# A change to a kernel

A Trainium2 kernel in raw Bass. Each change is traced through the code before it is run; then its result is given, and at the end why.

## The inputs

From the reference program:

~~~python
D_MODEL = 2048
BATCH = 1
SEQ = 256
DEPTH = 2
RET_HEAD_DIM = 256
RET_HEADS = (D_MODEL // 2) // RET_HEAD_DIM
RET_WIDTH = RET_HEADS * RET_HEAD_DIM
RET_CHUNK = 128
POOL_WINDOWS = (2, 4, 8, 16)
POOL_WIDTH = D_MODEL - RET_WIDTH
POOL_GROUP = POOL_WIDTH // len(POOL_WINDOWS)
EVEN_IN = 4 * RET_WIDTH + POOL_WIDTH
ATTN_HEAD_DIM = 64
ATTN_Q_HEADS = D_MODEL // ATTN_HEAD_DIM
ATTN_KV_HEADS = ATTN_Q_HEADS // 8
ATTN_GROUP = ATTN_Q_HEADS // ATTN_KV_HEADS
ATTN_Q_WIDTH = ATTN_Q_HEADS * ATTN_HEAD_DIM
ATTN_KV_WIDTH = ATTN_KV_HEADS * ATTN_HEAD_DIM
ODD_IN = ATTN_Q_WIDTH + 2 * ATTN_KV_WIDTH
WINDOW = 128
ATTN_BLOCK = 128
D_FF = 5632
CONV_WIDTH = 3
N_EVEN = (DEPTH + 1) // 2
N_ODD = DEPTH // 2
DEEPNORM_ALPHA = (2 * DEPTH) ** 0.25
DEEPNORM_BETA = (8 * DEPTH) ** -0.25
LN_EPS = 1e-5
kernel_name = 'hybrid_retention_pool_swa_sink_convffn'
_drawn_inputs = setup_inputs
def setup_inputs(seed: int = 0) -> dict:
    key = jax.random.key(seed)
    ks = jax.random.split(key, 16)
    def nrm(k, shape, scale):
        return jax.random.normal(k, shape, jnp.float32) * scale
    return {
        'x': nrm(ks[0], (BATCH, SEQ, D_MODEL), 1.0),
        'ln_gain': 1.0 + nrm(ks[1], (DEPTH, 2, D_MODEL), 0.02),
        'ln_bias': nrm(ks[2], (DEPTH, 2, D_MODEL), 0.02),
        'even_w_in': nrm(ks[3], (N_EVEN, D_MODEL, EVEN_IN), D_MODEL ** -0.5),
        'pool_w': nrm(ks[4], (N_EVEN, len(POOL_WINDOWS), POOL_GROUP, POOL_GROUP), POOL_GROUP ** -0.5),
        'pool_scale': 1.0 + nrm(ks[5], (N_EVEN, POOL_WIDTH), 0.1),
        'even_w_out': nrm(ks[6], (N_EVEN, D_MODEL, D_MODEL), DEEPNORM_BETA * D_MODEL ** -0.5),
        'attn_w_qkv': nrm(ks[7], (N_ODD, D_MODEL, ODD_IN), D_MODEL ** -0.5),
        'attn_b_qkv': nrm(ks[8], (N_ODD, ODD_IN), 0.02),
        'attn_sinks': nrm(ks[9], (N_ODD, ATTN_Q_HEADS), 0.5),
        'attn_w_out': nrm(ks[10], (N_ODD, ATTN_Q_WIDTH, D_MODEL), DEEPNORM_BETA * ATTN_Q_WIDTH ** -0.5),
        'ffn_w_in': nrm(ks[11], (DEPTH, D_MODEL, 2 * D_FF), D_MODEL ** -0.5),
        'ffn_conv_w': nrm(ks[12], (DEPTH, CONV_WIDTH, 2 * D_FF), CONV_WIDTH ** -0.5),
        'ffn_conv_b': nrm(ks[13], (DEPTH, 2 * D_FF), 0.02),
        'ffn_w_out': nrm(ks[14], (DEPTH, D_FF, D_MODEL), DEEPNORM_BETA * D_FF ** -0.5),
    }
def setup_inputs(seed=0):
    import zlib
    import numpy as np
    out = dict(_drawn_inputs(seed))
    spreads = {}
    factors = {'attn_b_qkv': 8.0, 'attn_sinks': 5.103, 'ffn_conv_b': 6.075}
    for name, (base, spread) in spreads.items():
        noise = np.random.default_rng([zlib.crc32(name.encode()), seed]).standard_normal(out[name].shape)
        drawn = base * np.exp(spread * noise) if base else spread * noise
        out[name] = jnp.asarray(drawn.astype(out[name].dtype))
    for name, factor in factors.items():
        out[name] = (out[name] * factor).astype(out[name].dtype)
    return out
~~~

## The kernel

This version passes the check below. Parts that the changes do not touch are left out, as marked.

~~~python
from contextlib import ExitStack
import numpy as np
import concourse.bass as bass
from concourse import mybir
F32 = mybir.dt.float32
F32R = mybir.dt.float32r
ALU = mybir.AluOpType
ACT = mybir.ActivationFunctionType
AX_X = mybir.AxisListType.X
P = 128
SEQ, D = 256, 2048
TOK = SEQ // P
KT = D // P
COLS = 512
GK = 4
KG = KT // GK
NCH = D // COLS
D_FF = 5632
FC = D_FF // COLS
# ... lines 20 to 33 left out
U_BANKS = {6: (0, 1, 2, 3), 7: (6, 7, 2, 3)}
U_HALVES = {6: (1, 0), 7: (0, 1)}
ARENA = 14864
FRONT = 8720
RING = 6
HI_LEAD, LO_LEAD = 4, 3
EVEN_COLS = [0, 512, 1024, 1536, 2048, 2560, 4096, 4608, 3072, 3584]
EVEN_OUT_KG = [2, 3, 0, 1]
ODD_COLS = [2048, 0, 512, 1024, 1536]
ODD_OUT_ORDER = [(0, 0), (1, 0), (0, 1), (1, 1), (0, 2), (1, 2), (2, 0), (2, 1), (0, 3), (1, 3), (2, 2), (2, 3)] + \
                [(3, kg) for kg in range(KG)]
ODD_OUT_BANKS = [0, 2, 4, 0]
ODD_OUT_ENDS = {9: 0, 10: 1, 12: 2}
S_EVEN_IN = 0
S_EVEN_OUT = S_EVEN_IN + len(EVEN_COLS) * KG
S_FFN0 = S_EVEN_OUT + NCH * KG
DUOS = FC // 2
PRODUCTS = 7
G_AT, V_AT, Q_AT, C_AT = [0] * FC, [0] * FC, [0] * DUOS, [0] * DUOS
FFN_GROUPS = 0
def place(table, i, n):
    global FFN_GROUPS
    table[i] = FFN_GROUPS
    FFN_GROUPS += n
for chunk in (0, 1):
    place(G_AT, chunk, KG)
    place(V_AT, chunk, KG)
for duo in range(DUOS):
    place(G_AT, 2 * duo + 2, KG)
    place(V_AT, 2 * duo + 2, KG)
    place(Q_AT, duo, PRODUCTS)
    if 2 * duo + 3 < FC:
        place(G_AT, 2 * duo + 3, KG)
        place(V_AT, 2 * duo + 3, KG)
    place(C_AT, duo, KG)
TAIL_AT = FFN_GROUPS
FFN_GROUPS += NCH
S_ODD_IN = S_FFN0 + FFN_GROUPS
S_ODD_OUT = S_ODD_IN + len(ODD_COLS) * KG
# ... lines 73 to 79 stand in the diff
        for l in range(2) for p in range(DUOS) for i, n in SUM_COUNTS.items()}
SLOT_OF = [s for s in range(S_END) if s not in SUMS or SUMS[s][0] == SUM_24]
LOAD_OF = {s: i for i, s in enumerate(SLOT_OF)}
FORMS = 8
X_11, X_21, D_3, X_12, X_22, D_1, D_2, D_4 = range(FORMS)
FORM_AT = {X_12: 0, X_22: 1, D_1: 2, D_2: 3, D_3: 4, D_4: 5}
READS = 9
FILL_X, FILL_RET, FILL_LN0, FILL_LN1, FILL_ATT, FILL_LN2 = 0, 8, 12, 20, 28, 36
FILL_LN = [FILL_LN0, FILL_LN1, FILL_LN2]
ATT_FILLS = 8
ATT_FILL_AT = {-7: [0], -5: [1], 0: [2, 3], 1: [4], 3: [5], 5: [6], 7: [7]}
FIRST_STEPS = [(0, 6), (0, 0), (0, 7), (0, 1), (0, 5), (0, 2), (0, 3), (1, 4), (1, 0), (1, 5), (1, 1), (1, 2), (1, 3),
               (2, 0), (2, 1), (2, 4), (2, 5), (2, 2), (2, 3), (3, 0), (3, 1), (3, 2), (3, 3), (3, 4), (3, 5)]
ENDS = 3
END_TURNS = {6: 0, 8: 1, 11: 2}
HALVES_BY = [1, 4, 5, 8]
def fill_bank(n):
    return 4 + n % 4
def turns(n):
    return n - ATT_FILLS if n >= FILL_LN2 else n
TP_EVEN = 0
TP_FFN0 = TP_EVEN + 12
TP_ODD = TP_FFN0 + 4 * FC
TP_FFN1 = TP_ODD + 1 + KT // 2
TP_FFN = [TP_FFN0, TP_FFN1]
RET_AT = 24
PARAMS_AT = 19
POOL_AT = 32
ATT_AT = S_ODD_IN + 2 * KG
BURSTS = PAIRS + 3
class Count:
    def __init__(self):
        self.n = 0
def build_trunk(nc, x, ln_gain, ln_bias, even_w_in, pool_w, pool_scale, even_w_out, attn_w_qkv, attn_b_qkv,
                attn_sinks, attn_w_out, ffn_w_in, ffn_conv_w, ffn_conv_b, ffn_w_out,
                decay, pool_taps, distance, out):
    tiled = lambda w: w.rearrange("(t p) n -> p t n", p=P)
    w_even_in, w_even_out = tiled(even_w_in[0]), tiled(even_w_out[0])
    w_qkv, w_att_out = tiled(attn_w_qkv[0]), tiled(attn_w_out[0])
    w_ffn_in = [tiled(ffn_w_in[l]) for l in range(2)]
    w_ffn_out = [tiled(ffn_w_out[l]) for l in range(2)]
    x_t = x[0].rearrange("(a p) d -> p a d", p=P)
    out_t = out[0].rearrange("(a p) d -> p a d", p=P)
    with ExitStack() as ctx:
        sb = lambda name, shape, dt=F32: ctx.enter_context(nc.sbuf_tensor(name, shape, dt))
        sem = lambda name: ctx.enter_context(nc.semaphore(name))
        xres = sb("xres", [P, TOK, D])
        T = sb("T", [P, KT, 2 * SEQ], F32R)
        with nc.sbuf_tensor("w_lo", [P, RING, GK, COLS], F32R) as w_lo:
            pass
        raw = sb("raw", [P, RING, GK, COLS])
        w_hi = sb("w_hi", [P, RING, GK, COLS], F32R)
        with nc.sbuf_tensor("pw", [P, 4, 2, 256], F32) as pw:
            pass
        gT = sb("gT", [P, TPC, 2 * SEQ], F32R)
        ident = sb("ident", [P, P])
        taps = sb("taps", [P, 8, FT])
        qk_bias = sb("qk_bias", [P, 18])
        p_scale = sb("p_scale", [P, 8])
        stats = sb("stats", [P, TOK, NCH + 1, 6])
        mean_var = sb("mean_var", [P, TOK, 2])
        rstd = sb("rstd", [P, TOK])
        shift = sb("shift", [P, 1])
        last_rstd = sb("last_rstd", [P, 1])
# ... lines 144 to 155 stand in the diff
            a = arena[:, used_words[0]:used_words[0] + n]
            used_words[0] += n
            assert used_words[0] <= ARENA, used_words[0]
            names = "abcd"[:len(shape)]
            if len(shape) > 1:
                a = a.rearrange(f"p ({' '.join(names)}) -> p {' '.join(names)}",
                                **{c: s for c, s in zip(names, shape)})
            return a
        qT = take(8, SEQ)
        kT = take(8, SEQ)
        v_nat = take(TOK, RW)
        uT = take(8, HALO + SEQ)
        y_nat = take(TOK, RW)
        rows = y_nat[:, 0].rearrange("p (t n) -> p t n", n=P)
        rows2 = y_nat[:, 1].rearrange("p (t n) -> p t n", n=P)
        prow, prow2 = rows[0:FT], rows2[0:18]
        probs = take(2, 3 * P)
        sums = [arena[:, used_words[0]:used_words[0] + 4 * (HALO + SEQ)].rearrange("p (a b) -> p a b", a=4)]
        dec = take(RH, 3 * P)
        sums.insert(0, take(4, HALO + SEQ))
        counts = take(4, HALO)
        pooledT = qT
        poolT = kT
        silu_g = v_nat
        r_stats = sb("r_stats", [P, TOK * RH, 6])
        r_mv = sb("r_mv", [P, TOK * RH, 2])
        r_std = sb("r_std", [P, TOK * RH, 1])
        used_words[0] = 0
        aqT = take(KT, SEQ)
        akT = take(KVH, SEQ)
        oT = take(KT, SEQ)
        av = take(TOK, KVH * AD)
        S = take(2, 2, 3 * P)
        PT = take(2, 3 * P)
        dist = take(3 * P)
        v_bias = take(KVH * AD)
        m_pair, nm, es, rs, rinv = (sb(f"att{i}", [P, PAIRS, 2, 2]) for i in range(5))
        neg_sink = sb("neg_sink", [P, AH, 2])
        sink_row = sb("sink_row", [P, AH])
        used_words[0] = 0
        lnp = take(2, D)
        half = sb("half", [P, 2, 2, SEQ])
# ... lines 198 to 211 left out
        hi_ready = sem("hi_ready")
        lo_ready = sem("lo_ready")
# ... lines 214 to 220 left out
        used = sem("used")
# ... lines 222 to 252 left out
        summed = sem("summed")
# ... lines 254 to 256 left out
        quad_read = sem("quad_read")
# ... lines 258 to 304 left out
        def form_value(f):
            if f == D_3:
                return diff
            g, a = {X_11: (0, 0), D_2: (0, 0), X_21: (0, 1), D_1: (0, 1), X_12: (1, 0), D_4: (1, 0), X_22: (1, 1)}[f]
            return gated[:, g, :, P * a:P * a + P]
        def ffn_counts(l):
            return S_FFN[l], TP_FFN[l], (2 * DUOS + NCH) * l
        @block.sync
        def _(sp):
            def load(s, source):
                i = LOAD_OF[s]
                if i >= RING:
                    sp.wait_ge(used, SLOT_OF[i - RING] + 1)
                sp.dma_start(raw[:, i % RING], source).then_inc(raw_landed[i % RING], 16)
            def load_params(m):
                l, which = divmod(m, 2)
                sp.dma_start(lnp[:, 0], ln_gain[l, which:which + 1, :].to_broadcast([P, D])) \
                    .then_inc(lnp_landed, 16)
                sp.dma_start(lnp[:, 1], ln_bias[l, which:which + 1, :].to_broadcast([P, D])) \
                    .then_inc(lnp_landed, 16)
            def cols(c, n=COLS):
                return slice(c, c + n)
            def even_in(s):
                c, kg = divmod(s - S_EVEN_IN, KG)
                load(s, w_even_in[:, GK * kg:GK * kg + GK, cols(EVEN_COLS[c])])
            def hidden(l, s, c, value):
                for kg in range(KG):
                    load(s + kg, w_ffn_in[l][:, GK * kg:GK * kg + GK, cols(c * COLS + value * D_FF)])
            def out_block(l, s, c, n):
                load(s, w_ffn_out[l][:, GK * c:GK * c + GK, cols(n * COLS)])
            def ffn(l):
                base = S_FFN[l]
                def chunk(c):
                    hidden(l, base + G_AT[c], c, 0)
                    hidden(l, base + V_AT[c], c, 1)
                chunk(0)
                chunk(1)
                for p in range(DUOS):
                    a, b = 2 * p, 2 * p + 1
# ... lines 344 to 351 stand in the diff
                    for i in range(KG):
                        out_block(l, s + i, (a, b)[i % 2], 2 + i // 2)
                for n in range(NCH):
                    if n == 2:
                        sp.wait_ge(used, base + Q_AT[DUOS - 1] + PRODUCTS)
                        load_params(2 * l + 1)
                    out_block(l, base + TAIL_AT + n, FC - 1, n)
            for n in range(NCH):
                if n == 0:
                    sp.dma_start(xres[:, :, cols(0, 256)], x_t[:, :, cols(0, 256)]).then_inc(x_first, 16)
                    for k in range(GK):
                        sp.dma_start(raw[:, 0, k], w_even_in[:, k, cols(EVEN_COLS[0])]) \
                            .then_inc(first_landed[k] if k < GK - 1 else raw_landed[0], 16)
                        if k == 0:
                            sp.dma_start(xres[:, :, cols(256, 256)], x_t[:, :, cols(256, 256)]) \
                                .then_inc(x_landed[0], 16)
                else:
                    sp.dma_start(xres[:, :, cols(n * COLS)], x_t[:, :, cols(n * COLS)]).then_inc(x_landed[n], 16)
                    if n == 1:
                        for k in range(GK):
                            sp.dma_start(raw[:, 1, k], w_even_in[:, GK + k, cols(EVEN_COLS[0])]) \
                                .then_inc(second_landed[k] if k < GK - 1 else raw_landed[1], 16)
                    else:
                        even_in(n)
            for s in range(NCH, 10):
                even_in(s)
            sp.dma_start(prow2[0:8, 1], pool_scale[0].rearrange("(t p) -> t p", p=P)).then_inc(const_landed, 16)
            sp.dma_start(prow2[:, 0], attn_b_qkv[0, 0:18 * P].rearrange("(t p) -> t p", p=P)) \
                .then_inc(const_landed, 16)
            for l in range(2):
                for k in range(CONV):
                    sp.dma_start(prow[:, 4 * l + k], ffn_conv_w[l, k].rearrange("(t p) -> t p", p=P)) \
                        .then_inc(const_landed, 16)
                sp.dma_start(prow[:, 4 * l + 3], ffn_conv_b[l].rearrange("(t p) -> t p", p=P)) \
                    .then_inc(const_landed, 16)
            sp.dma_start(dec, decay).then_inc(const_landed, 16)
            sp.dma_start(counts, pool_taps[0:1, :, 0:HALO].to_broadcast([P, 4, HALO])).then_inc(const_landed, 16)
            sp.dma_start(pw[:], pool_w[0].rearrange("g (t p) n -> p g t n", p=P)).then_inc(const_landed, 16)
            sp.dma_start(sink_row[:], attn_sinks.to_broadcast([P, AH])).then_inc(const_landed, 16)
# ... lines 391 to 439 left out
        def _(act):
# ... lines 441 to 500 left out
            def ln_root(m, a):
                act.wait_ge(var_ready, 2 + TOK * m + a)
                nc.scalar.activation(rstd[:, a:a + 1], mean_var[:, a, 1:2], ACT.Sqrt, bias=ln_eps[:],
# ... lines 504 to 568 left out
            def feed_forward(l):
                base, tp, _ = ffn_counts(l)
                gp = 2 * FC * l
                def kind_halves(c, value, bank, ended):
                    for q in range(2):
                        halves(tp + 4 * c + 2 * value + q, bank + 2 * q, ended)
                def chunk_gelu(c, q):
                    gelu(gp + 2 * c + q + 1, q)
                def form_high(p, f):
# ... lines 578 to 581 left out
                    else:
                        act.wait_ge(formed, 4 * (DUOS * l + p) + (D_3, D_1, D_2, D_4).index(f) + 1)
                    nc.scalar.activation(form_at(f)[:, :, 0], form_value(f), ACT.Copy).then_inc(form_hi, 1)
                def gated_high(q):
                    act.wait_ge(gated_out, gp + 2 * (FC - 1) + q + 1)
# ... lines 587 to 605 left out
                kind_halves(0, 1, 4, s)
                for j in range(KG):
                    high(s + j + HI_LEAD)
                s = base + V_AT[1]
                kind_halves(1, 0, 0, s)
                for j in range(KG):
                    high(s + j + HI_LEAD)
                    if j in (1, 2):
                        chunk_gelu(1, j - 1)
                    if j == 2:
                        for f in (X_11, X_21, D_3):
                            form_high(0, f)
                for p in range(DUOS):
                    a, b, x = 2 * p + 2, 2 * p + 3, 4 * (p % 2)
                    y = 4 - x
                    s = base + G_AT[a]
                    if p == 0:
                        kind_halves(1, 1, 4, s)
                        for j in range(KG):
                            high(s + j + HI_LEAD)
                            if j == 2:
                                form_high(p, X_12)
                                form_high(p, X_22)
                            if j == 3:
                                for f in (D_1, D_2, D_4):
                                    form_high(p, f)
                    else:
                        for j in range(KG):
                            if j == 0:
                                act.wait_ge(used, s)
                                form_high(p, X_11)
                                form_high(p, X_21)
                            high(s + j + HI_LEAD)
                            if j == 0:
                                form_high(p, D_3)
                                form_high(p, X_12)
                            if j == 1:
                                form_high(p, X_22)
                                form_high(p, D_1)
                            if j == 2:
                                form_high(p, D_2)
                                form_high(p, D_4)
                    s = base + V_AT[a]
                    kind_halves(a, 0, x, s)
                    for j in range(KG):
# ... lines 651 to 662 stand in the diff
                        kind_halves(b, 0, x, s)
                        for j in range(KG):
                            high(s + j + HI_LEAD)
                            if j in (1, 2):
                                chunk_gelu(b, j - 1)
                        s = base + C_AT[p]
                        kind_halves(b, 1, y, s)
# ... lines 670 to 676 stand in the diff
                        gated_high(j - 1)
                    if j == 3:
                        scale_gain(2 * l + 1)
            feed_forward(0)
            def attention(s):
                b = s - 1 - ATT_AT
                if 0 <= b - 2 < PAIRS:
                    act.wait_ge(att_turned, b - 1)
                    nc.scalar.activation(PT, ps[:, 6:8, 0:3 * P], ACT.Copy).then_inc(att_pt, 1)
                for j in ATT_FILL_AT.get(s - S_ODD_OUT, ()):
                    act.wait_ge(att_out, 2 * j + 2)
                    if j >= 2:
                        act.wait_ge(used, S_ODD_OUT)
                    nc.scalar.activation(att_tiles(j)[:, :, 0:SEQ], oT[:, 2 * j:2 * j + 2], ACT.Copy).then_inc(t_hi, 1)
                if 0 <= b < PAIRS:
                    act.wait_ge(att_max, b + 1)
                    for a in range(2):
                        for blk, (lo, n) in enumerate(((0, P), (P, 2 * P))):
                            nc.scalar.activation(S[:, b % 2, a, lo:lo + n], S[:, b % 2, a, lo:lo + n], ACT.Exp,
                                                 bias=nm[:, b, a, blk:blk + 1],
                                                 accum_out=rs[:, b, a, blk:blk + 1])
                    nc.scalar.activation(es[:, b], es[:, b], ACT.Exp).then_inc(att_exp, 1)
            norm_fill(1, S_ODD_IN)
            for s in range(S_ODD_IN + 1, S_FFN1 - 2):
                if s == S_ODD_IN + KG:
                    act.wait_ge(akv_ready, 1)
                    act.wait_ge(added, TP_ODD)
                    nc.scalar.activation(half[:, TP_ODD % 2], ps[:, 0:2, 0:SEQ], ACT.Copy).then_inc(half_out, 1)
                if s == S_ODD_IN + KG + 2:
                    act.wait_ge(added, TP_ODD + 1)
                    act.dma_start(akT[64:128, 0:KVH:2], akT[0:64, 0:KVH:2]).then_inc(key_copied, 16)
                    act.dma_start(akT[0:64, 1:KVH:2], akT[64:128, 1:KVH:2]).then_inc(key_copied, 16)
                cc = (s - S_ODD_IN) // KG - 2
                if (s - S_ODD_IN) % KG == 0 and 0 <= cc < 4:
                    for q in range(2):
                        halves(TP_ODD + 1 + 2 * cc + q, q_bank(cc) + 2 * q, s)
                attention(s)
                high(s + HI_LEAD)
# ... lines 715 to 734 left out
        def _(dve):
# ... lines 736 to 741 left out
            def low(s):
                if s >= S_END:
                    return
                dve.wait_ge(hi_ready, s + 1)
                vec.tensor_tensor(lo_at(s), raw_at(s), w_hi[:, s % RING].bitcast(F32),
                                  ALU.subtract).then_inc(lo_ready, 1)
# ... lines 748 to 827 left out
            def second_half_norm(m, s):
# ... lines 829 to 833 left out
                low(s + 2)
# ... lines 835 to 838 left out
                low(s + 3)
                norm_low(m, 7)
            def projection_norm(m, bank, count_in, s):
                low(s + 1)
# ... lines 843 to 872 left out
            vec.memset(ln_eps[:], EPS)
# ... lines 874 to 881 left out
            low(KG)
            for s in range(1, S_EVEN_OUT):
# ... lines 884 to 902 left out
                if s > 1:
                    low(s + LO_LEAD)
# ... lines 905 to 942 left out
            for s in range(S_EVEN_OUT, S_FFN0 - 2):
# ... lines 944 to 948 left out
                low(s + LO_LEAD)
            projection_norm(0, 2, (proj_added, NCH), S_FFN0)
            def feed_forward(l):
                base, tp, outs = ffn_counts(l)
                gp = 2 * FC * l
# ... lines 954 to 969 left out
                            chain(ins)
                        else:
                            ins.then_inc(conv_done, 1)
                def gate_pair(c, q, bank):
                    convolve(c, 0, q, conv_g, bank)
                def value_pair(c, q, bank):
                    to = gated[:, c % 2]
                    convolve(c, 1, q, to, bank)
                    dve.wait_ge(gelu_out, gp + 2 * c + q + 1)
                    vec.tensor_tensor(to[:, 2 * q:2 * q + 2], to[:, 2 * q:2 * q + 2], conv_g[:, 2 * q:2 * q + 2],
                                      ALU.mult).then_inc(gated_out, 1)
                def gated_low(q):
                    dve.wait_ge(g_hi, 2 * l + q + 1)
                    vec.tensor_tensor(T[:, 2 * q:2 * q + 2, SEQ:2 * SEQ], gated[:, 0, 2 * q:2 * q + 2],
                                      T[:, 2 * q:2 * q + 2, 0:SEQ].bitcast(F32), ALU.subtract) \
                        .then_inc(g_ready, 1)
                def form_low(p, f):
                    dve.wait_ge(form_hi, FORMS * (DUOS * l + p) + f + 1)
                    vec.tensor_tensor(form_at(f)[:, :, 1], form_value(f), form_at(f)[:, :, 0].bitcast(F32),
                                      ALU.subtract).then_inc(form_ready, 1)
                def first_forms(p):
                    dve.wait_ge(gated_out, gp + 4 * p + 2)
                    vec.tensor_tensor(diff, form_value(X_11), form_value(X_21), ALU.subtract).then_inc(formed, 1)
                    for f in (X_11, X_21, D_3):
                        form_low(p, f)
                def second_forms(p):
                    n = 4 * (DUOS * l + p)
                    dve.wait_ge(gated_out, gp + 4 * p + 4)
                    vec.tensor_tensor(form_value(D_1), form_value(X_22), form_value(X_21), ALU.subtract) \
                        .then_inc(formed, 1)
                    form_low(p, X_12)
                    dve.wait_ge(formed, n + 2)
                    vec.scalar_tensor_tensor(form_value(D_2), form_value(D_1), -1.0, form_value(X_11),
                                             ALU.mult, ALU.subtract).then_inc(formed, 1)
                    form_low(p, X_22)
                    dve.wait_ge(formed, n + 3)
                    vec.scalar_tensor_tensor(form_value(D_4), form_value(X_12), -1.0, form_value(D_2),
                                             ALU.mult, ALU.subtract).then_inc(formed, 1)
# ... lines 1008 to 1019 stand in the diff
                    dve.wait_ge(summed, n + 1)
                    vec.tensor_tensor(raw_at(q + SUM_124), raw_at(q + SUM_12), raw_at(q + W_22), ALU.add) \
                        .then_inc(summed, 1)
                def last_weight_sum(p):
                    q, n = base + Q_AT[p], 4 * (DUOS * l + p)
                    dve.wait_ge(*landed(q + W_21))
                    dve.wait_ge(summed, n + 3)
                    vec.tensor_tensor(raw_at(q + SUM_ALL), raw_at(q + SUM_124), raw_at(q + W_21), ALU.add) \
                        .then_inc(summed, 1)
                def take_product(p, i, bank, a, n, sign, before=0):
                    r, c = READS * (DUOS * l + p), slice(COLS * n, COLS * n + COLS)
                    if before:
                        dve.wait_ge(quad_read, r + before)
                    vec.scalar_tensor_tensor(xres[:, a, c], ps[:, bank], sign / ALPHA, xres[:, a, c],
                                             ALU.mult, ALU.add).then_inc(quad_read, 1)
                for j in range(1, 8):
                    low(base + j + LO_LEAD)
                    if j in (5, 6):
                        gate_pair(0, j - 5, None)
                s = base + G_AT[1]
                for j in range(KG):
                    if j < 2:
                        value_pair(0, j, 4)
                    low(s + j + LO_LEAD)
                s = base + V_AT[1]
                for j in range(KG):
                    if j < 2:
                        gate_pair(1, j, 0)
                    low(s + j + LO_LEAD)
                    if j == 2:
                        first_forms(0)
                for p in range(DUOS):
                    a, b, x = 2 * p + 2, 2 * p + 3, 4 * (p % 2)
                    y = 4 - x
                    s = base + G_AT[a]
                    for j in range(KG):
                        if p == 0 and j < 2:
                            value_pair(1, j, 4)
                        if p > 0 and j == 0:
                            dve.wait_ge(used, s)
                            add_chunk(3, 4 - x + 2, ffn_added)
                            first_forms(p)
                        low(s + j + LO_LEAD)
                        if j == 1:
                            second_forms(p)
                        if j == 2:
                            last_forms(p)
                    s = base + V_AT[a]
                    for j in range(KG):
# ... lines 1069 to 1095 stand in the diff
                    take_product(p, 8, x + 3, 1, 0, 1.0, 6)
                    low(s + 5 + LO_LEAD)
                    low(s + 6 + LO_LEAD)
                    if b < FC:
                        s = base + G_AT[b]
                        for j in range(KG):
                            if j < 2:
                                value_pair(a, j, y)
                            low(s + j + LO_LEAD)
                        s = base + V_AT[b]
                        for j in range(KG):
                            if j < 2:
                                gate_pair(b, j, x)
                            low(s + j + LO_LEAD)
                        s = base + C_AT[p]
                        for j in range(KG):
                            if j < 2:
                                value_pair(b, j, y)
                            if j == 2:
                                dve.wait_ge(used, s + 2)
                                add_chunk(2, x, ffn_added)
                            low(s + j + LO_LEAD)
# ... lines 1118 to 1131 stand in the diff
                m, out0, s1 = 2 * l + 1, outs + 2 * DUOS, tail + NCH
                def last_piece_added(i):
                    c = slice(3 * COLS + 256 * i, 3 * COLS + 256 * i + 256)
                    if i == 0:
                        dve.wait_ge(last_piece, 1)
                    else:
                        dve.wait_ge(used, s1)
                    vec.scalar_tensor_tensor(xres[:, 1, c], ps[:, last_bank(3) + 1 - i, 0:256], 1.0 / ALPHA,
                                             xres[:, 1, c], ALU.mult, ALU.add).then_inc(ffn_added, 1)
                    dve.wait_ge(ffn_added, out0 + NCH + i)
                    return vec.bn_stats(stats[:, 1, NCH - 1 + i], xres[:, 1, c])
                def last_rescaled(q):
                    vec.scalar_tensor_tensor(xres[:, 1, columns(q)], xres[:, 1, columns(q)], last_rstd[:],
                                             lnp[:, 1, columns(q)], ALU.mult, ALU.add).then_inc(last_second, 1)
                low(s1)
                dve.wait_ge(used, s1 - ENDS)
                add_chunk(0, last_bank(0), ffn_added, out0 + 1)
                for n in range(1, NCH):
                    dve.wait_ge(last_half, HALVES_BY[m] - NCH + 1 + n)
                    ins = add_half(0, n, last_bank(n))
                    if n == 1 and l == 0:
                        low(s1 + 1)
                    if n == 1 and l == 1:
                        dve.wait_ge(gain_ready, m + 1)
                        vec.tensor_tensor(xres[:, 1, columns(0)], xres[:, 1, columns(0)], lnp[:, 0, columns(0)],
                                          ALU.mult).then_inc(last_gained, 1)
                chain(ins)
                def second_half(n):
                    dve.wait_ge(used, s1 - NCH + 1 + n)
                    return add_half(1, n, last_bank(n) + 1, (ffn_added, out0 + 1 + n))
                if l == 0:
                    first_half_norm(m, second_half)
                    chain(second_half(3))
                    second_half_norm(m, s1)
                else:
                    inverse_root(m, 0, [columns(0), columns(1)])
                    vec.scalar_tensor_tensor(shift[:], mean_var[:, 0, 0:1], -1.0, rstd[:, 0:1],
                                             ALU.mult, ALU.mult).then_inc(shift_ready, 1)
                    rescale(0, columns(0))
# ... lines 1171 to 1227 left out
            for s in range(S_ODD_IN + 1, S_FFN1 - 2):
# ... lines 1229 to 1261 left out
                low(s + LO_LEAD)
# ... lines 1263 to 1265 left out
        def _(pe):
            mm = nc.tensor.matmul
            def ready(s):
                pe.wait_ge(lo_ready, s + 1)
# ... lines 1270 to 1330 left out
            def first_step(s, k):
# ... lines 1332 to 1338 left out
                ready(s) if last else pe.wait_ge(first_lo, (GK - 1) * s + k + 1)
# ... lines 1340 to 1342 left out
            def start_chunk():
# ... lines 1344 to 1362 left out
                for kg in range(2, KG):
                    for part in range(2):
# ... lines 1365 to 1367 left out
                        for k in (2 * part, 2 * part + 1):
                            pe.wait_ge(first_lo, (GK - 1) * kg + k + 1) if k < GK - 1 else ready(kg)
# ... lines 1370 to 1381 left out
            def ends_first(blocks, each):
                for s, src, tile, bank, start, stop in blocks:
                    ready(s)
# ... lines 1385 to 1395 left out
            def token_halves(s0, m):
# ... lines 1397 to 1408 left out
                for kg in (0, 1):
                    rows(kg)
                    ready(s0 + kg)
# ... lines 1412 to 1422 left out
                for kg in (0, 1, 2):
# ... lines 1424 to 1430 left out
                    if kg == 0:
                        ready(s0 + 2)
# ... lines 1433 to 1436 left out
                ready(s0 + 3)
# ... lines 1438 to 1445 left out
            for s in range(KG, S_EVEN_OUT):
# ... lines 1447 to 1456 left out
                ready(s)
# ... lines 1458 to 1518 left out
            for i in range(NCH * KG - ENDS):
# ... lines 1520 to 1531 left out
                ready(s)
# ... lines 1533 to 1549 left out
                mm(ps[:, bank], ident[:], xres[:, 1, 0:COLS], start=True, stop=False)
                pe.wait_ge(mean_diag, 1)
                mm(ps[:, bank], diag_mean[:], lnp[:, 0, 0:COLS], start=False, stop=False)
                pe.wait_ge(std_diag, 1)
                mm(ps[:, bank], diag_std[:], lnp[:, 1, 0:COLS], start=False, stop=True).then_inc(last_mixed, 1)
            def form_product(s, f, bank, start, stop=True, more=False):
                for k in range(GK):
                    x_hi, x_lo = form_at(f)[:, k, 0], form_at(f)[:, k, 1]
                    w, last = w_hi[:, s % RING, k], stop and k == GK - 1
                    mm(ps[:, bank], x_hi, w, start=start and k == 0, stop=False, skip_group_check=more)
                    mm(ps[:, bank], x_hi, lo_at(s)[:, k], start=False, stop=False, skip_group_check=more)
                    ins = mm(ps[:, bank], x_lo, w, start=False, stop=last, skip_group_check=more)
                return ins
            def feed_forward(l):
                base, tp, outs = ffn_counts(l)
                token_halves(base, 2 * l)
                def turn_gate():
                    pe.wait_ge(half_out, tp + 2)
                    for j in range(TPC):
                        for a in range(TOK):
                            ins = nc.tensor.transpose(ps[:, 2 + j // 2, SEQ * (j % 2) + P * a:SEQ * (j % 2) + P * a + P],
                                                      tokens(tp + a)[:, P * j:P * j + P], ident[:])
                    ins.then_inc(gate_turned, 1)
                def hidden(at, bank, waits=(), gate=False):
                    s = base + at
                    for kg in range(KG):
                        if kg == 1 and gate:
                            turn_gate()
                        ready(s + kg)
                        turned_block(s + kg, kg, range(bank, bank + TPC), waits if kg == 0 else ()).then_inc(used, 1)
                def evicted(c, value):
                    n = tp + 4 * c + 2 * value
                    return (added, n + 1), (added, n + 2)
                def quad(p, x):
                    s, r = base + Q_AT[p], READS * (DUOS * l + p)
                    pe.wait_ge(form_ready, FORMS * (DUOS * l + p + 1))
                    pe.wait_ge(*evicted(2 * p + 2, 0)[1])
                    ready(s)
# ... lines 1588 to 1605 stand in the diff
                        s, bank = base + C_AT[p] + i, x + 2 * (i // 2)
                        ready(s)
                        if i % 2 == 0:
                            pe.wait_ge(*waits[i // 2])
                        for a, f in enumerate(((X_11, X_21), (X_12, X_22))[i % 2]):
                            ins = form_product(s, f, bank + a, i % 2 == 0, i % 2 == 1)
                        ins.then_inc(used, 1)
                hidden(V_AT[0], 4, gate=True)
                hidden(G_AT[1], 0, evicted(0, 0))
                hidden(V_AT[1], 4, evicted(0, 1))
                for p in range(DUOS):
                    a, b, x = 2 * p + 2, 2 * p + 3, 4 * (p % 2)
                    y, r = 4 - x, READS * (DUOS * l + p)
                    hidden(G_AT[a], x, evicted(1, 0) if p == 0 else evicted(a - 1, 1))
                    hidden(V_AT[a], y, evicted(1, 1) if p == 0 else ((ffn_added, outs + 2 * p - 1),
                                                                     (ffn_added, outs + 2 * p)))
                    quad(p, x)
                    waits = ((quad_read, r + 7), (quad_read, r + READS))
                    if b < FC:
                        hidden(G_AT[b], x, waits)
                        hidden(V_AT[b], y, evicted(a, 1))
                        waits = evicted(b, 0)
                    pair_output(p, x, waits)
                s, c = base + TAIL_AT, FC - 1
                pe.wait_ge(g_ready, 2 * l + 2)
                pe.wait_ge(*evicted(c, 1)[1])
                ready(s)
                for a in range(TOK):
                    ins = plain_tile(s, T, 0, last_bank(0) + a, a, True, True)
                ins.then_inc(used, 1)
                pe.wait_ge(ffn_added, outs + 2 * DUOS)
                ends = [(s + n, T, 0, last_bank(n), True, True) for n in range(1, NCH)]
                ends_first(ends, True)
                if l == 0:
                    ends_second(ends, 1)
                else:
                    ends_second(ends[:-1], None)
                    last_block(ends[-1][0])
                    last_rows(outs + 2 * DUOS)
# ... lines 1645 to 1690 left out
            for s in range(S_ODD_IN + KG, S_ODD_OUT):
                c, kg = divmod(s - S_ODD_IN - KG, KG)
                ready(s)
# ... lines 1694 to 1703 left out
            for i, (n, kg) in enumerate(ODD_OUT_ORDER[:-ENDS]):
# ... lines 1705 to 1714 left out
                ready(s)
# ... lines 1716 to 1738 left out
    before = np.where(j > i, j - i - P, MASKED)
# ... lines 1740 to 1758 left out
~~~

## The check

Each version is built for the chip and then run in the instruction-level simulator with its race detector on. The run must end, and the outputs must be finite and agree with the reference within bounds. A version can fail by a data race, a semaphore race, a deadlock, NaN or inf, wrong values, a read of memory that it has not written, or a refusal by the build. The simulator fills memory that was never written with NaN and refuses most reads of bytes that still belong to an earlier tile. The race detector takes semaphore waits and drains, with what follows from them, as order. Queue order serves between TensorE's matmuls and transposes, except in the row-tile case below; on another engine it does not order a compute instruction's write after an earlier compute instruction's read, whatever the distance. It also counts as data races, when nothing orders them, two engines on one PSUM bank and 32-partition quadrant, reads included; two matmuls from different row tiles of one tiling mode into one bank and quadrant; and two Pool instructions in which different Q7 cores both read or both write the same 16 partitions, the cores being counted from each operand's start partition. A wait on an engine's compute instruction covers its earlier compute instructions. Most reads of SBUF or PSUM bytes last written under another tensor's name are refused, padding included.

## Change 1, to the kernel above

~~~diff
--- before.py
+++ after.py
@@ -73,7 +73,7 @@
 S_FFN1 = S_ODD_OUT + NCH * KG
 S_END = S_FFN1 + FFN_GROUPS
 S_FFN = [S_FFN0, S_FFN1]
-SUM_12, W_11, W_22, SUM_24, SUM_124, W_21, SUM_ALL = range(PRODUCTS)
+SUM_12, W_11, SUM_24, W_22, SUM_124, W_21, SUM_ALL = range(PRODUCTS)
 SUM_PLACES = {SUM_12: 1, SUM_124: 0, SUM_ALL: 1}
 SUM_COUNTS = {SUM_12: 1, SUM_24: 2, SUM_124: 3, SUM_ALL: 4}
 SUMS = {S_FFN[l] + Q_AT[p] + i: (i, 4 * (DUOS * l + p) + n)
@@ -144,12 +144,12 @@
         minus = sb("minus", [P, P])
         diag_mean = sb("diag_mean", [P, P])
         diag_std = sb("diag_std", [P, P])
-        ln_eps = sb("ln_eps", [P, 1])
         with nc.sbuf_tensor("sum_lo", [P, 2, GK, COLS], F32R) as sum_lo:
             with nc.sbuf_tensor("front", [P, FRONT - 2 * D], F32):
                 with nc.sbuf_tensor("forms", [P, FORMS - 2, TPC, 2, P], F32R) as forms:
                     pass
         arena = sb("arena", [P, ARENA])
+        ln_eps = sb("ln_eps", [P, 1])
         used_words = [0]
         def take(*shape):
             n = int(np.prod(shape))
@@ -344,8 +344,8 @@
                     chunk(a + 2)
                     q, s = base + Q_AT[p], base + C_AT[p]
                     out_block(l, q + W_11, a, 0)
+                    out_block(l, q + SUM_24, a, 1)
                     out_block(l, q + W_22, b, 1)
-                    out_block(l, q + SUM_24, a, 1)
                     out_block(l, q + W_21, b, 0)
                     if b + 2 < FC:
                         chunk(b + 2)
@@ -651,12 +651,12 @@
                         high(s + j + HI_LEAD)
                         if j in (1, 2):
                             chunk_gelu(a, j - 1)
+                    kind_halves(a, 1, y, base + V_AT[a] + KG)
                     s = base + Q_AT[p]
                     for j in range(PRODUCTS):
                         high(s + j + HI_LEAD)
                     if b < FC:
                         s = base + G_AT[b]
-                        kind_halves(a, 1, y, base + V_AT[a] + KG)
                         for j in range(KG):
                             high(s + j + HI_LEAD)
                         s = base + V_AT[b]
@@ -670,7 +670,6 @@
                         for j in range(KG):
                             high(s + j + HI_LEAD)
                 s = base + C_AT[DUOS - 1]
-                kind_halves(FC - 1, 1, 4, s)
                 for j in range(KG + 2):
                     high(s + j + HI_LEAD)
                     if j in (1, 2):
@@ -1008,12 +1007,14 @@
                 def last_forms(p):
                     for f in (D_1, D_2, D_4):
                         form_low(p, f)
-                def weight_sums(p):
-                    q, n = base + Q_AT[p], 4 * (DUOS * l + p)
+                def first_weight_sum(p):
+                    q = base + Q_AT[p]
                     dve.wait_ge(*landed(q + W_11))
                     dve.wait_ge(*landed(q + SUM_24))
                     vec.tensor_tensor(raw_at(q + SUM_12), raw_at(q + W_11), raw_at(q + SUM_24), ALU.add) \
                         .then_inc(summed, 1)
+                def weight_sums(p):
+                    q, n = base + Q_AT[p], 4 * (DUOS * l + p)
                     dve.wait_ge(*landed(q + W_22))
                     vec.tensor_tensor(raw_at(q + SUM_24), raw_at(q + SUM_24), raw_at(q + W_22), ALU.add) \
                         .then_inc(summed, 1)
@@ -1069,27 +1070,29 @@
                         if j < 2:
                             gate_pair(a, j, x)
                         if j == 1:
+                            first_weight_sum(p)
+                        if j == 2:
                             weight_sums(p)
                         low(s + j + LO_LEAD)
                     s = base + Q_AT[p]
                     low(s + LO_LEAD)
                     dve.wait_ge(used, s + 1)
+                    take_product(p, 0, x, 1, 1, -1.0)
                     last_weight_sum(p)
-                    take_product(p, 0, x, 1, 1, -1.0)
                     low(s + 1 + LO_LEAD)
                     dve.wait_ge(used, s + 2)
                     take_product(p, 1, x + 1, 0, 0, 1.0)
                     low(s + 2 + LO_LEAD)
                     dve.wait_ge(used, s + 3)
-                    take_product(p, 2, x, 0, 1, -1.0)
+                    take_product(p, 2, x + 3, 1, 1, -1.0, 1)
                     low(s + 3 + LO_LEAD)
                     dve.wait_ge(used, s + 4)
-                    take_product(p, 3, x + 3, 1, 1, -1.0, 1)
+                    take_product(p, 3, x, 0, 1, -1.0)
                     low(s + 4 + LO_LEAD)
                     dve.wait_ge(used, s + 5)
-                    take_product(p, 4, x + 1, 0, 1, -1.0, 3)
+                    take_product(p, 4, x + 1, 0, 1, -1.0, 4)
                     take_product(p, 5, x + 1, 1, 0, 1.0)
-                    take_product(p, 6, x + 1, 1, 1, -1.0, 4)
+                    take_product(p, 6, x + 1, 1, 1, -1.0, 3)
                     dve.wait_ge(used, s + 6)
                     take_product(p, 7, x + 2, 0, 0, 1.0, 2)
                     dve.wait_ge(used, s + 7)
@@ -1118,14 +1121,15 @@
                 tail, c = base + TAIL_AT, FC - 1
                 s = base + C_AT[DUOS - 1]
                 for j in range(KG):
+                    if j < 2:
+                        value_pair(c, j, 4)
+                    low(s + j + LO_LEAD)
+                    if j == 1:
+                        gated_low(0)
                     if j == 2:
+                        gated_low(1)
                         dve.wait_ge(used, s + 2)
                         add_chunk(2, 0, ffn_added)
-                    low(s + j + LO_LEAD)
-                    if j < 2:
-                        value_pair(c, j, 4)
-                    else:
-                        gated_low(j - 2)
                 dve.wait_ge(used, tail)
                 add_chunk(3, 2, ffn_added)
                 low(tail + LO_LEAD)
@@ -1588,18 +1592,18 @@
                     form_product(s + SUM_12, D_1, x, True).then_inc(used, 1)
                     ready(s + W_11)
                     form_product(s + W_11, X_11, x + 1, True).then_inc(used, 1)
+                    ready(s + SUM_24)
+                    form_product(s + SUM_24, D_3, x + 3, True).then_inc(used, 1)
                     ready(s + W_22)
                     pe.wait_ge(quad_read, r + 1)
                     form_product(s + W_22, D_4, x, False, more=True).then_inc(used, 1)
-                    ready(s + SUM_24)
-                    form_product(s + SUM_24, D_3, x + 3, True).then_inc(used, 1)
                     ready(s + SUM_124)
                     pe.wait_ge(quad_read, r + 2)
                     form_product(s + SUM_124, D_2, x + 1, False, more=True).then_inc(used, 1)
                     ready(s + W_21)
                     form_product(s + W_21, X_12, x + 2, True).then_inc(used, 1)
                     ready(s + SUM_ALL)
-                    pe.wait_ge(quad_read, r + 4)
+                    pe.wait_ge(quad_read, r + 3)
                     form_product(s + SUM_ALL, X_22, x + 3, False, more=True).then_inc(used, 1)
                 def pair_output(p, x, waits):
                     for i in range(KG):
~~~

### Trace

1. The hunks, in order.
- Constants: `SUM_24` becomes slot 2 and `W_22` slot 3. This touches `SUMS`, `SLOT_OF` and `LOAD_OF`.
- Allocation: `ln_eps` moves behind `arena`, so `sum_lo`, `front`, `forms` and `arena` move down.
- Sync: the load of `SUM_24` comes before that of `W_22`.
- ACT: `kind_halves(a, 1, y, ...)` moves ahead of the product loop, and the separate last call goes.
- DVE: `first_weight_sum` is split from `weight_sums`. It runs at j=1 and the rest at j=2.
- DVE: `last_weight_sum` follows `take_product(p, 0, ...)`, and products 2 and 3 swap with new `before` counts.
- DVE tail: `value_pair` and `gated_low` come earlier.
- PE: the `SUM_24` product precedes `W_22`, and `SUM_ALL` waits for r + 3.

2. Constants and loads. The loaded slots in a quad are q+1, q+2, q+3 and q+5, that is `W_11`, `SUM_24`, `W_22`, `W_21`. The sync queue issues them in that order, so `LOAD_OF` grows by one per load. The load of `W_22` looks six loads back (`SUM_24`, `W_11`, V3, V2, V1, V0) and waits for `used` of V0 + 1. PE reaches that from lows which DVE issues by j=0 of the V loop. No cycle arises there.

3. Allocation. `sum_lo` has 2·4·512 = 4096 words, `front` has 8720 − 4096 = 4624, and `forms` has 6·4·2·128 = 6144. The total is 14864, which is `ARENA`. The three scoped tensors are released before `arena` is taken, so `arena` covers exactly their bytes, and `sum_lo` is its first 4096 words. Moving four bytes per partition to the far side shifts all of them together. `vec.memset(ln_eps[:], EPS)` still writes `ln_eps`. Its address stays 4-byte aligned, which is what the Trainium skill's SBUF page asks of an fp32 operand. This hunk closes.

4. ACT halves. For p=0, x=0 and y=4, PE's quad writes banks 0 to 3 while `halves` reads from banks 4 to 7, after `used` reaches V_AT[a]+KG. For p=4, a=10 and y=4, the bank the removed call named. No shared bank arises from the move, and the call still occurs once for each a.

5. Products. Bank x holds D_1·SUM_12, is read by product 0, and then gains D_4·W_22 after `pe.wait_ge(quad_read, r + 1)`. Product 3 reads it after `used` s+4, which is now the `W_22` step. Bank x+3 gets D_3·SUM_24, and product 2 reads it after `used` s+3. `SUM_ALL` adds to that bank after r + 3, which is product 2 complete.
For `xres` (1, 1): product 0, then product 2 with before=1, then product 6 with before=3. For (0, 1): product 3, then product 4 with before=4. For (1, 0): product 5, then product 8 with 6. For (0, 0): product 1, then product 7 with 2. Every count matches its predecessor, and the signs follow the same sources as before.

6. ACT and DVE interlock in the V loop. ACT at j=0 issues `high` of V_AT+4, which is `SUM_12`, and needs `summed` n+1. DVE supplies it at j=1 after both gate pairs. ACT at j=2 issues `high(SUM_24)`, needing n+2, which DVE supplies at j=2. Is there a cycle through DVE's `low(SUM_12)` at j=1? It needs only `hi_ready` of `SUM_12`, given at ACT's j=0. No deadlock appears.

7. The new gap between the sums. DVE now runs, at j=1, `first_weight_sum(p)` and then `low(s + j + LO_LEAD)`. With s = V_AT[a], j=1 and `LO_LEAD` 3, that is `low(V_AT[a] + 4)` = `low(q + SUM_12)`. At j=2 `weight_sums` runs `vec.tensor_tensor(raw_at(q + SUM_124), raw_at(q + SUM_12), raw_at(q + W_22), ALU.add)`. Does `raw_at(SUM_12)` still hold the sum?

8. `low` writes `lo_at(s)` from `raw_at(s)` minus `w_hi`. The bodies of `raw_at` and `lo_at` are left out, so the overlay is inferred from the allocations. For loaded slots, `w_lo` is opened and released immediately before `raw` with the same shape, so its low words fall on `raw` in place. For the sums, `sum_lo` has two places, `SUM_PLACES` names places 0 and 1, and `sum_lo` lies on the first 4096 words of `arena`.
Could the unrounded sums sit elsewhere? The other 4624 words of `front` must hold `gated` (2·4·256 = 2048) and, by their use, `conv_g` (1024) and `diff` (512), and cannot hold another 4096. The printed sizes leave the same bytes as the home of both forms, as `raw` is for `w_lo`.

9. The old code fits this reading. It finished `SUM_12`, `SUM_24` and `SUM_124` at j=1, ahead of `low(SUM_12)` in the same trip. It also ran `last_weight_sum`, which reads `SUM_124`, ahead of `low(s + 1 + LO_LEAD)` = `low(q+4)` = `low(SUM_124)`. The new code keeps the second order but breaks the first.

10. Consequence at l=0, p=0. `low(SUM_12)` replaces place 1 with the residual W_11+W_12 minus its rounded part, written under `sum_lo`. At j=2 DVE reads those bytes as the sum, under the unrounded sum's name. The check refuses most reads of bytes last written under another tensor's name. If the name were shared, `SUM_124` would be residual + W_22, and `SUM_ALL` would inherit it.

11. Ordering of the same pair. Between them DVE waits on `landed(q + W_22)` and `summed` n+1; neither covers `low`. The Trainium skill's Vector engine page says the drain does not make a same-engine read after write safe. So this read is also unordered against the write, a second way to report the same place.
The in-place `SUM_24` write after its read in `first_weight_sum` is ordered: `low(SUM_12)` waited on `hi_ready`, which ACT raised after `summed` n+1.

12. `last_weight_sum` rewrites place 1 after `used` s+1, which follows the PE read of `SUM_12`'s low part; `take_product` 0 between them touches only `xres` and bank x. In the tail, `gated_low(0)` waits for `g_hi` from ACT's j=1, after DVE has already issued both value pairs and `low(s+4)`. No cycle shows.

13. Weighing. Products, loads and banks close. The certain fault is the read of `SUM_12` after its own `low`, met in the first duo of the first feed-forward on every schedule. The forecast is a refused read of bytes that now belong to `sum_lo`. A race report on the same pair is next most likely, and wrong values follow if the names are shared in the unseen helpers.

Verdict before the run: it reads memory that it has not written, or goes out of bounds (chance of passing: 4 in 100).

### Result

The version failed with a data race.

~~~text
RaceCondition: Single-core race (core 0)
READ(arena) without proper synchronization with prior op WRITE(sum_lo) which is DVE instruction #303, but this READ is only synchronized with DVE instructions through #302.
Prior Instruction I-3447 : DVE TensorTensor wait:S[hi_ready]>=81 out=[dt.float32r@sum_lo_set+2048:[[4096, 128], [1, 2048]]] in=[dt.float32@arena_set+2048:[[14864, 128], [1, 2048]], dt.float32@w_hi_set+4096:[[12288, 128], [1, 2048]]] op=AluOpType.subtract  update:S[lo_ready]++1
Current Instruction I-3451 : DVE TensorTensor wait:S[summed]>=1 out=[dt.float32@arena_set:[[14864, 128], [1, 2048]]] in=[dt.float32@arena_set+2048:[[14864, 128], [1, 2048]], dt.float32@raw_set+8192:[[12288, 128], [1, 2048]]] op=AluOpType.add  update:S[summed]++1
~~~

## Trying a fix

Steps 7 and 11 found this fault. I-3447, DVE #303, is `low(SUM_12)`, writing `sum_lo_set+2048`. I-3451 reads `arena_set+2048`, the same place 1, for `SUM_124`, synchronized only through #302. Waiting would deliver the residual, so the read must avoid `SUM_12`: `W_11` plus updated `SUM_24` is the same sum.

~~~diff
--- before.py
+++ after.py
@@ -1019,7 +1019,8 @@
                     vec.tensor_tensor(raw_at(q + SUM_24), raw_at(q + SUM_24), raw_at(q + W_22), ALU.add) \
                         .then_inc(summed, 1)
-                    dve.wait_ge(summed, n + 1)
-                    vec.tensor_tensor(raw_at(q + SUM_124), raw_at(q + SUM_12), raw_at(q + W_22), ALU.add) \
+                    dve.wait_ge(summed, n + 2)
+                    vec.tensor_tensor(raw_at(q + SUM_124), raw_at(q + W_11), raw_at(q + SUM_24), ALU.add) \
                         .then_inc(summed, 1)
+                    dve.wait_ge(summed, n + 3)
                 def last_weight_sum(p):
                     q, n = base + Q_AT[p], 4 * (DUOS * l + p)
~~~

`low(W_11)` and `low(SUM_24)` come after `weight_sums`, so both raw operands are intact, and `summed` n + 2 covers the new `SUM_24`. The wait for n + 3 orders those later `low` writes behind the reads; DVE itself supplies the count, so neither wait can deadlock. The sum is only rounded in another order. The remaining risk is a fault hidden behind the first, likely in the moved `kind_halves` or the tail, whose helpers are left out. Chance of passing: 84 in 100.

The patched version passed the check.

The run bears out the overwritten sum as the fault. It does not test the added wait for n + 3 alone, and the patched version was not run on a chip. The patch cures the fault and keeps the split and the place of `low(SUM_12)`; it changes the rounding order and adds the wait for n + 3. "so the read must avoid `SUM_12`" overstates: reading it ahead of its `low` would also do. `last_weight_sum` already reads `SUM_124` ahead of its `low`.

## Why change 1 failed

A sum has to be read before its own low part replaces it, and a later read of those bytes needs a wait or an explicit drain that covers the write. The first half comes from the shared bytes, the second from the check's rule on order. Before the change all three sums stood ahead of that `low`.

A chip would be harmed: the add comes after the overwrite in program order. The Vector engine page says that one intervening DVE op removes the stale reads measured there, and the `SUM_24` add stands between the two. The add would then read the residual, and `SUM_124` and `SUM_ALL` would be wrong (not run). Only a read that came before the overwrite landed would still find the right sum.

The trace in hindsight. The place was right; the ranking in step 13 was wrong. Steps 9 to 11 reached the exact pair, but a "refused read of bytes that now belong to `sum_lo`" was put ahead of the race, which step 11 called only "a second way to report the same place". What was assumed without checking is that the name refusal is met before the race detector. The rule that the detector "takes semaphore waits and drains" as order gave a complete race on its own, and the run met that first.

Step 2 counts correctly: the sixth load before `W_22` is slot V_AT[a] + 0, so the wait is for V_AT[a] + 1.

To carry over. When a sum is computed in memory that a later low-part write reuses, check that every reader of the sum is issued before that write; where a reader comes after it and no semaphore wait or drain, with what follows from them, orders the pair on VectorE, forecast the race.
